# A change to a kernel

A Trainium2 kernel in raw Bass. Each change is traced through the code before it is run; then its result is given, and at the end why.

## The inputs

From the reference program:

~~~python
D_MODEL = 1024
BATCH = 1
SEQ = 512
DEPTH = 1
SSM_HEADS = 16
SSM_HEAD_DIM = 64
SSM_WIDTH = SSM_HEADS * SSM_HEAD_DIM
SSM_GROUPS = 2
SSM_STATE = 128
CONV_WIDTH = 4
CHUNK = 128
CONV_DIM = SSM_WIDTH + 2 * SSM_GROUPS * SSM_STATE
ATT_HEADS = 16
ATT_HEAD_DIM = 64
ATT_WIDTH = ATT_HEADS * ATT_HEAD_DIM
Q_BLOCK = 128
MIX_WIDTH = SSM_WIDTH + ATT_WIDTH
D_FF = 4 * D_MODEL
SPLITS = [SSM_WIDTH,
          SSM_WIDTH + CONV_DIM,
          SSM_WIDTH + CONV_DIM + SSM_HEADS,
          SSM_WIDTH + CONV_DIM + SSM_HEADS + ATT_WIDTH,
          SSM_WIDTH + CONV_DIM + SSM_HEADS + 2 * ATT_WIDTH,
          SSM_WIDTH + CONV_DIM + SSM_HEADS + 3 * ATT_WIDTH]
IN_COLS = SPLITS[-1] + ATT_HEADS
DEEPNORM_ALPHA = (2.0 * DEPTH) ** 0.25
DEEPNORM_BETA = (8.0 * DEPTH) ** -0.25
LN_EPS = 1e-5
RMS_EPS = 1e-5
CHUNK_2 = 64
N_PREV_CHUNKS = 8
BAND = N_PREV_CHUNKS + 1
D_MIX = D_MODEL
HEAD_DIM = 64
ATTN_WIDTH = D_MIX // 2
N_ATTN_HEADS = ATTN_WIDTH // HEAD_DIM
CONV_K = 3
def setup_inputs(seed=0):
    out = dict(first_inputs(seed))
    for name, value in second_inputs(seed + 1).items():
        if name != "x":
            out[name + "_2"] = value
    return out
def setup_inputs(seed=0):
    import zlib
    import numpy as np
    out = dict(_drawn_inputs(seed))
    spreads = {}
    factors = {'b_ada': 2.808,
     'conv_b': 8.0,
     'ssm_norm_w': 2.728,
     'ln1_b': 4.015,
     'ln2_b': 4.179,
     'q_norm_g_2': 8.0,
     'k_norm_g_2': 8.0,
     'rel_bias_2': 8.0}
    for name, (base, spread) in spreads.items():
        noise = np.random.default_rng([zlib.crc32(name.encode()), seed]).standard_normal(out[name].shape)
        drawn = base * np.exp(spread * noise) if base else spread * noise
        out[name] = __import__('jax').numpy.asarray(drawn.astype(out[name].dtype))
    for name, factor in factors.items():
        out[name] = (out[name] * factor).astype(out[name].dtype)
    return out
~~~

## The kernel

This version passes the check below. Parts that the changes do not touch are left out, as marked.

~~~python
from contextlib import ExitStack
import numpy as np
import concourse.bass as bass
from concourse import mybir
F32 = mybir.dt.float32
F32R = mybir.dt.float32r
ALU = mybir.AluOpType
ACT = mybir.ActivationFunctionType
AX = mybir.AxisListType.X
P = 128
S = 512
D = 1024
TB = S // P
KT = D // P
# ... lines 15 to 25 left out
FF = 4096
QUARTERS = FF // D
# ... lines 28 to 34 left out
U_XBC = 1
# ... lines 36 to 41 left out
U_WO2 = U_WO1 + 4
U_FF1 = U_WO2 + 4
QK_UNITS = tuple(range(U_QK, U_QK + 2)) + tuple(range(U_QK1, U_QK1 + 6))
U_QKV2 = U_FF1 + 8 * QUARTERS
U_CP = U_QKV2 + 6
U_WO3 = U_CP + 4
U_FF2 = U_WO3 + 4
UNITS = U_FF2 + 8 * QUARTERS
# ... lines 50 to 54 left out
N_FF1 = (6, 2)
N_QKV2 = (N_FF1[0] + 2 * QUARTERS, N_FF1[1] + 2 * QUARTERS)
N_WO3 = (N_QKV2[0] + 2, N_QKV2[1] + 1)
N_FF2 = (N_WO3[0] + 1, N_WO3[1] + 1)
P_WO2 = 1
P_FF1 = P_WO2 + 2
# ... lines 61 to 73 stand in the diff
XS_ORDER = (8, 9, 0, 2, 4, 6, 1, 3, 5, 7)
SSM_BANKS = (0, 1, 2, 3, 4, 5, 0, 1)
ADA_COL = 256
PT_BANKS = ((7, 2, 3), (1, 2, 3))
# ... lines 78 to 90 left out
        self.eng, self.sem, self.n, self.extra = eng, sem, 0, 0
# ... lines 92 to 95 left out
    def enter(self, i, per, first=0):
        self.start, self.per, self.extra = self.n, per, i * per - first * per
# ... lines 98 to 100 left out
def build(nc, x, c, w_ada, b_ada, w_in, conv_w, conv_b, dt_bias, a_log, d_skip, ssm_norm_w, f_bias,
# ... lines 102 to 104 left out
    with ExitStack() as ctx:
        def sb(name, shape, dt=F32):
            return ctx.enter_context(nc.sbuf_tensor(name, shape, dt))
        def sem(name):
            return ctx.enter_context(nc.semaphore(name))
        bank = [ctx.enter_context(nc.psum_tensor(f"bank{b}", [P, 512], F32)) for b in range(8)]
        raw = sb("raw", [P, 2, 2048])
        w_hi = sb("w_hi", [P, 2, 2048], F32R)
        w_lo = sb("w_lo", [P, 2, 2048], F32R)
# ... lines 114 to 116 left out
        a_hi, a_lo = [None] * 2, [None] * 2
        for n in (1, 0):
            a_hi[n], a_lo[n] = sb(f"a_hi{n}", [P, KT, S], F32R), sb(f"a_lo{n}", [P, KT, S], F32R)
        tmp = sb("tmp", [P, 2, S])
# ... lines 121 to 155 left out
        x1 = view(14336, TB, D)
        row = view(18432, 4, D)
        rl = view(0, 2, S)
        qkv2 = view(4096, 3, TB, 512)
# ... lines 160 to 168 left out
        ident = sb("ident", [P, P])
# ... lines 170 to 180 left out
        mod = sb("mod", [P, 80])
# ... lines 182 to 185 left out
        st = sb("st", [P, 16])
# ... lines 187 to 189 left out
        mv = sb("mv", [P, TB, 2])
        nhalf = sb("nhalf", [P, 64])
# ... lines 192 to 197 left out
        V_BADA, V_CONVW, V_CONVB, V_SSM = 0, 48, 96, 108
# ... lines 199 to 201 left out
        landed = [sem("landed0"), sem("landed1")]
        dt_hi_made, dt_made, x0_lo = sem("dt_hi_made"), sem("dt_made"), sem("x0_lo")
        w_hi_made, w_lo_made, ticks = sem("w_hi_made"), sem("w_lo_made"), sem("ticks")
        evac = [sem("evac0"), sem("evac1")]
        even_done = sem("even_done")
        turned = sem("turned")
        tile_made, a_hi_made, a_lo_made = sem("tile_made"), sem("a_hi_made"), sem("a_lo_made")
# ... lines 209 to 230 left out
        inv_made, inv_out, inv_in = sem("inv_made"), sem("inv_out"), sem("inv_in")
        band_hi, band_lo = sem("band_hi"), sem("band_lo")
        square_made, square_added, square_mm = sem("square_made"), sem("square_added"), sem("square_mm")
        s_mm, mx_made, p_made = sem("s_mm"), sem("mx_made"), sem("p_made")
# ... lines 235 to 241 stand in the diff
        rel_raw, ext_made = sem("rel_raw"), sem("ext_made")
        ext_out, rel_in, rel_made, pool_in = sem("ext_out"), sem("rel_in"), sem("rel_made"), sem("pool_in")
        rel_flip, bias_made = sem("rel_flip"), sem("bias_made")
        m_made, m_mm, out_sent = sem("m_made"), sem("m_mm"), sem("out_sent")
# ... lines 246 to 254 left out
        block = ctx.enter_context(nc.Block())
# ... lines 256 to 264 left out
        def pairs_loaded(u0):
            return sum(u <= u0 and u % 2 == u0 % 2 for u in QK_UNITS)
# ... lines 267 to 272 left out
        def own(half):
            return slice(HD * half, HD * half + HD)
        def other(half):
            return slice(HD - HD * half, P - HD * half)
        def by_query(features, side):
            return features.rearrange("p (q n) -> p q n", q=TB)[:, (slice(0, 4, 3), slice(1, 3))[side]]
# ... lines 279 to 284 stand in the diff
            return att[:, h // 2] if h < 16 else att2[:, h // 2 % 2]
        band_q, band_k = a_hi[1][:, 0:4].bitcast(F32), a_lo[1][:, 0:4].bitcast(F32)
        dt_hi = a_hi[1][:, 0].rearrange("p (k n) -> p k n", k=KT)
        dt_lo = a_lo[1][:, 0].rearrange("p (k n) -> p k n", k=KT)
        @block.sync
        def _(sp):
            def load(i, per, u0, src, k, split=True):
                if split and not (isinstance(i, int) and i * per + u0 < 3):
                    sp.wait_ge(w_lo_made, at(i, per, u0 - 1))
                sp.dma_start(raw[:, u0 % 2].rearrange("p (k n) -> p k n", k=k), src).then_inc(landed[u0 % 2], 16)
            def columns(i, per, u0, w, col, split=True):
                load(i, per, u0, w[:, :, bass.ds(col, 256)], 8, split)
# ... lines 297 to 337 left out
            def feed_forward(u0, w1, w2):
                with sp.Fori(0, QUARTERS) as i:
                    for b in range(4):
                        columns(i, 8, u0 + b, w1, at(i, D, 256 * b))
                    for b in range(4):
                        rows(i, 8, u0 + 4 + b, w2, at(i, 8, 4 * (b % 2)), 512 * (b // 2))
# ... lines 344 to 392 left out
        def _(pool):
            link = Link(pool, pool_link)
            def constants():
# ... lines 396 to 412 left out
                pool.memset(nhalf[:], -0.5).then_inc(consts, 1)
# ... lines 414 to 417 left out
            def inv_root(n, src, dst, scale, eps, signal, o=0):
                link(pool.tensor_scalar(st2[:, o:o + n], src, scale, eps, ALU.mult, ALU.add))
                pool.tensor_tensor(dst, st2[:, o:o + n], nhalf[:, 0:n], ALU.pow).then_inc(signal, 1)
            def head_root(n):
                pool.wait_ge(qk_sq, n + 1)
                part = head_rs[:, 32 * n:32 * n + 32]
                inv_root(32, part, part, 1.0 / HD, EPS2, qk_rs, 32 * n)
# ... lines 425 to 437 stand in the diff
            def save_rows():
                pool.wait_ge(scanned, 5)
                pool.dma_start(acs_d, dtf[0:16, 1, :]).then_inc(acs_out, 16)
                hi_part, rest = dtf[32:48, 3, :], dtf[32:48, 4, :]
                pool.wait_ge(w_lo_made, U_XBC + 5)
                pool.tensor_copy(hi_part.bitcast(F32R), dtf[32:48, 1, :]).then_inc(cum_hi, 1)
                pool.wait_ge(cum_hi, 1)
                pool.tensor_tensor(rest.bitcast(F32R), dtf[32:48, 1, :], hi_part, ALU.subtract).then_inc(cum_hi, 1)
                pool.wait_ge(cum_hi, 2)
                pool.dma_start(ncum_d[0], hi_part.bitcast(F32R)).then_inc(cum_out, 16)
                pool.dma_start(ncum_d[1], rest.bitcast(F32R)).then_inc(cum_out, 16)
# ... lines 449 to 490 left out
            def relative_mask():
                pool.wait_ge(rel_in, 32)
                pool.memset(relt[0:64, 0, :, 0:64], NEG).then_inc(rel_made, 1)
# ... lines 494 to 496 left out
            for part in range(4):
                if part % 2 == 0:
                    pool.wait_ge(w_hi_made, 1 + part // 2)
                cols = slice(512 * part, 512 * part + 512)
                ins = pool.tensor_tensor(w_lo[:, U_XBC % 2, cols], raw[:, U_XBC % 2, cols], w_hi[:, U_XBC % 2, cols].bitcast(F32), ALU.subtract)
# ... lines 502 to 516 left out
            def add_squares(pair):
                pool.wait_ge(square_made, pair + 1)
                if pair == 1:
                    ins = pool.tensor_tensor(square_sum, tmp[:, 0], tmp[:, 1], ALU.add)
                else:
                    pool.wait_ge(square_added, pair - 1)
                    ins = pool.tensor_tensor(square_sum, square_sum, tmp[:, pair % 2], ALU.add)
                ins.then_inc(square_added, 1)
# ... lines 525 to 537 left out
            lo(U_WO2)
            lo(U_WO2 + 1)
            rms_root(1, RMS_EPS)
            lo(U_WO2 + 2)
            load_row(1, ln1_g)
# ... lines 543 to 552 stand in the diff
                    for b in range(8):
                        lo(u0 + b + 2, i, 8)
# ... lines 555 to 573 stand in the diff
                pool.wait_ge(cp_read, 5 + n)
                link(pool.tensor_tensor(z, z, y, ALU.mult))
                link(pool.tensor_scalar(y, z, v1[:, V_CW2 + 4 + n:V_CW2 + 5 + n], None, ALU.mult))
                for lag in (1, 2):
                    w = v1[:, V_CW2 + 4 - 2 * lag + n:V_CW2 + 5 - 2 * lag + n]
                    link(pool.tensor_scalar(part[:, lag:], z[:, 0:S - lag], w, None, ALU.mult))
                    link(pool.tensor_tensor(y[:, lag:], y[:, lag:], part[:, lag:], ALU.add))
            def gate_conv(n):
                pool.wait_ge(cp_read, 7 + n)
                pool.wait_ge(a_lo_made, T_MIX + 2 + n)
                pool.tensor_tensor(tmp[:, 0], cp[:, 4 + n], cp[:, n], ALU.mult).then_inc(tile_made, 1)
            for u in range(U_CP, U_WO3):
# ... lines 586 to 595 left out
            pool.tensor_tensor(st[:, 12:16], st[:, 4:8], st[:, 4:8], ALU.mult).then_inc(r2_made, 1)
            feed_forward(U_FF2, 6)
        @block.scalar
        def _(act):
            link = Link(act, act_link)
            def hi(u0, i=0, per=0, late=0):
                act.wait_ge(landed[u0 % 2], at(i, 8 * per, 16 * (u0 // 2 + u0 % 2 + pairs_loaded(u0))))
                if not (isinstance(i, int) and i * per + u0 < 3):
                    act.wait_ge(ticks, at(i, 2 * per, 2 * u0 - 2 + late))
                act.activation(w_hi[:, u0 % 2], raw[:, u0 % 2], ACT.Copy).then_inc(w_hi_made, 1)
            def turned_hi(r0, buf, k, b, scale, bias=None):
                act.wait_ge(turned, r0 + k + 1)
                if bias is None:
                    act.activation(a_hi[buf][:, k], bank[b][:], ACT.Copy, scale=scale).then_inc(a_hi_made, 1)
# ... lines 610 to 616 stand in the diff
                    act.wait_ge(a_hi_made, t0 + k + 1)
                    if t0 + k >= 2:
                        act.wait_ge(a_lo_made, t0 + k - 1)
                    act.activation(tmp[:, k % 2], a_hi[buf][:, k].bitcast(F32), ACT.Identity, scale=-1.0, bias=bias(k)).then_inc(tile_made, 1)
                for k in range(KT):
                    turned_hi(r0, buf, k, k, scale(k), bias(k))
# ... lines 623 to 630 stand in the diff
                for t in range(TB):
                    act.wait_ge(after, n(t))
                    act.activation(junk, src[:, t], ACT.Square, accum_out=st[:, t:t + 1]).then_inc(y_sq, 1)
                    act.wait_ge(y_sq, 4 * turn + t + 1)
            def probabilities(h, src, dst):
                act.wait_ge(mx_made, h + 1)
                for q in range(TB):
                    n = (q + 1) * P
                    act.activation(dst[:, QO[q]:QO[q] + n], src(q), ACT.Exp, bias=mxs[:, h % 2, q:q + 1],
# ... lines 640 to 645 left out
            def fetch_inverse(h):
# ... lines 647 to 649 left out
                dst = inv_row if h < 16 else inv_row2
# ... lines 651 to 668 left out
            def feed_forward(u0, m0, n0, i, units):
                for b in range(2):
                    for j in range(4):
                        if j == 2:
                            hi(u0 + 2 * b + 2, i, 8)
                        elif b and j == 0:
                            hi(u0 + 3, i, 8)
                        k = 4 * b + j
                        act.wait_ge(ticks, at(i, 16, 2 * (u0 + 2 * b) + j + 1))
                        act.wait_ge(tile_made, at(i, 8, m0 + k - 1))
                        act.activation(rl[:, k % 2], bank[4 * b + j][:], ACT.Relu).then_inc(evac[b], 1)
                        act.wait_ge(evac[b], at(i, 8, 4 * n0[b] + j + 1))
                        act.activation(a_hi[1][:, k], rl[:, k % 2], ACT.Square).then_inc(a_hi_made, 1)
                for b in range(5, units):
                    hi(u0 + b, i, 8)
# ... lines 684 to 717 left out
            def copy_xs(m):
                b = XS_ORDER[m]
                act.wait_ge(xs_t, m + 1)
                dst = xs[:, b // 2, 512 * (b % 2):512 * (b % 2) + 512] if b < 8 else \
# ... lines 722 to 744 left out
            for n in range(CT):
                q = XBC_ORDER[n]
                act.wait_ge(ticks, 2 * U_XBC + n + 1)
                act.activation(xbc[:, q], bank[XBC_BANK[n % 4]][:], ACT.Identity, scale=v0[:, V_CONVW + 3 * CT + q:V_CONVW + 3 * CT + q + 1],
                               bias=v0[:, V_CONVB + q:V_CONVB + q + 1]).then_inc(tap_made, 1)
# ... lines 750 to 778 left out
            def split_hi(n, b):
# ... lines 780 to 783 left out
                for half in range(2):
                    first, second = (k_pair if n % 2 else q_pair)(pair, half)
# ... lines 786 to 811 left out
            def wo1_tile(n):
# ... lines 813 to 817 left out
                act.activation(yacc[:, t, 512 * half:512 * half + 512], bank[n % 2][:], ACT.Copy,
                               scale=st[:, 4 + t:5 + t]).then_inc(yacc_read, 1)
# ... lines 820 to 870 left out
            act.activation(st[:, 0:4], bank[2][:, 0:4], ACT.Copy).then_inc(y_sq, 4)
            act.wait_ge(ticks, 2 * U_WO1 + 7)
            hi(U_WO2)
            act.wait_ge(ticks, 2 * U_WO1 + 8)
            for n in (6, 7):
                wo1_tile(n)
            hi(U_WO2 + 1)
# ... lines 878 to 903 stand in the diff
            act.wait_ge(rel_flip, 1)
            for n in range(2):
                for half in range(2):
                    act.activation(relt[:, 1 - n, 4 * half:4 * half + 4].rearrange("p s k -> p (s k)"), bank[REL_BANKS[n][half]][:], ACT.Copy)\
                        .then_inc(bias_made, 1)
            hi(U_CP + 2)
            for n, band in enumerate((band_q, band_k)):
# ... lines 911 to 913 left out
            def mix_hi(j):
                act.wait_ge(tile_made, M_MIX + j + 1)
                act.activation(a_hi[1][:, MIX_K[j]], tmp[:, 0], ACT.Copy).then_inc(a_hi_made, 1)
            def band_high(pair):
                act.wait_ge(o_made, 16 + 2 * pair + 2)
                act.activation(a_hi[1][:, pair], att2[:, pair % 2], ACT.Copy).then_inc(band_hi, 1)
# ... lines 920 to 950 left out
            feed_forward(U_FF2, M_HID2, N_FF2, QUARTERS - 1, 8)
        @block.vector
        def _(dve):
            link = Link(dve, dve_link)
            def tile_lo(t0, m0, buf, k, i=0, per=0):
                dve.wait_ge(a_hi_made, at(i, per, t0 + 1))
                dve.tensor_tensor(a_lo[buf][:, k], tmp[:, m0 % 2], a_hi[buf][:, k].bitcast(F32), ALU.subtract)\
                    .then_inc(a_lo_made, 1)
            def tmp_free(t0, i=0, per=0):
                if not (isinstance(i, int) and i * per + t0 < 2):
                    dve.wait_ge(a_lo_made, at(i, per, t0 - 1))
            def split_affine(m0, buf, scale):
# ... lines 963 to 968 stand in the diff
                    dve.scalar_tensor_tensor(a_lo[buf][:, k0 + k], bank[banks[k]][:], scale(k), a_hi[buf][:, k0 + k].bitcast(F32),
                                             ALU.mult, ALU.subtract).then_inc(a_lo_made, 1)
            def maxima(h, src):
                if h:
                    dve.wait_ge(mx_made, h)
                for q in range(TB):
                    ins = dve.reduce_max(rinv[:, 0, q:q + 1], src(q), AX)
                link(ins)
# ... lines 977 to 990 left out
            def att_low(pair):
                dve.wait_ge(a_hi_made, T_ATT + pair + 1)
                dve.scalar_tensor_tensor(a_lo[0][:, pair], att[:, pair], v1[:, V_ATT + pair:V_ATT + pair + 1],
                                         a_hi[0][:, pair].bitcast(F32), ALU.mult, ALU.subtract).then_inc(a_lo_made, 1)
            def band_low(pair):
                dve.wait_ge(band_hi, pair + 1)
                dve.tensor_tensor(a_lo[1][:, pair], att2[:, pair % 2], a_hi[1][:, pair].bitcast(F32), ALU.subtract).then_inc(band_lo, 1)
            def half_stats(t, half):
                ins = dve.bn_stats(stat[:, 2 * t + half], x1[:, t, 512 * half:512 * half + 512])
                if half:
                    link(ins)
                    link(dve.bn_aggr(mv[:, t], stat[:, 2 * t:2 * t + 2].rearrange("p a b -> p (a b)")))
                    dve.tensor_scalar(mv[:, t, 1:2], mv[:, t, 1:2], LN_EPS, None, ALU.add).then_inc(ln_var, 1)
# ... lines 1004 to 1017 stand in the diff
                    dve.tensor_tensor(x1[:, t], x1[:, t], row[:, 2], ALU.add).then_inc(ln_made, 1)
            def wait_row(u0, p0, t, i=0, u_per=0, p_per=0):
                if t % 2 == 0:
                    dve.wait_ge(even_done, at(i, 2 * p_per, 2 * p0 + t // 2 + 1))
                else:
                    dve.wait_ge(ticks, at(i, 2 * u_per, 2 * u0 + 3 + t // 2))
            def feed_forward(u0, t0, m0, n0, p0, i, add):
                for b in range(2):
                    for j in range(4):
                        k = 4 * b + j
                        dve.wait_ge(evac[b], at(i, 8, 4 * n0[b] + j + 1))
                        tmp_free(t0 + k, i, 8)
                        dve.tensor_tensor(tmp[:, k % 2], rl[:, k % 2], rl[:, k % 2], ALU.mult).then_inc(tile_made, 1)
                        dve.wait_ge(tile_made, at(i, 8, m0 + k + 1))
                        tile_lo(t0 + k, m0 + k, 1, k, i, 8)
                for b in range(2):
                    for t in range(TB):
                        wait_row(u0 + 4 + 2 * b, p0 + b, t, i, 8, 2)
                        dve.wait_ge(evac[b], at(i, 8, 4 * (n0[b] + 1) + t))
                        add(b, t, slice(512 * b, 512 * b + 512))
            def weigh(acc, src, before, signal, middle=None, between=None):
# ... lines 1039 to 1041 left out
                for k in range(1, KT):
# ... lines 1043 to 1046 left out
                    ins = dve.scalar_tensor_tensor(acc, src(k), cact[:, k:k + 1], acc, ALU.mult, ALU.add)
# ... lines 1048 to 1054 left out
            def start():
# ... lines 1056 to 1067 left out
                for half in range(2):
                    cols = slice(1024 * half, 1024 * half + 1024)
# ... lines 1070 to 1079 left out
            def softplus(part):
# ... lines 1081 to 1099 left out
                else:
# ... lines 1101 to 1106 left out
                    for ch in range(TB):
                        cols = slice(ch * P, ch * P + P)
# ... lines 1109 to 1112 left out
            def convolve(n):
                q = XBC_ORDER[n]
                dve.wait_ge(tap_made, n + 1)
                for lag in (1, 2, 3):
                    w = V_CONVW + (3 - lag) * CT + q
                    ins = dve.scalar_tensor_tensor(xbc[:, q, lag:], bank[XBC_BANK[n % 4]][:, 0:S - lag], v0[:, w:w + 1],
# ... lines 1119 to 1137 left out
            def ssd():
# ... lines 1139 to 1160 left out
                for ch in range(TB):
# ... lines 1162 to 1169 left out
                    if ch:
                        for g in range(2):
                            part = slice(512 * g, 512 * g + 512)
                            d = e[:, 0, 8 * g:8 * g + 8].unsqueeze(2).broadcast_to([P, 8, HD])
                            ins = dve.tensor_tensor(by_head(off[:, part]), by_head(bank[2 + g][:]), d, ALU.mult)
                        link(ins)
                        link(dve.tensor_tensor(yc, off, yc, ALU.add))
                    for g in range(2):
                        part = slice(512 * g, 512 * g + 512)
                        dve.tensor_tensor(yc[:, part], bank[g][:], yc[:, part], ALU.add).then_inc(y_made, 1)
                    if ch < TB - 1:
                        if ch:
                            link(dve.tensor_tensor(by_head(prev), by_head(prev), per_head(e[:, 1]), ALU.mult))
                        for g in range(2):
                            part = slice(512 * g, 512 * g + 512)
# ... lines 1185 to 1224 left out
            def window_sums(n):
                src, at_ = cp[:, 6 + n], 0
                for lag in (1, 2) if n == 0 else (1, 2, 4, 8):
                    dst = cp[:, at_]
# ... lines 1229 to 1231 left out
            def pooling(n):
                u = cp[:, 6 + n]
                for po, place, w in ((0, 0, 2 if n == 0 else 8), (64, 1, 4 if n == 0 else 16)):
# ... lines 1235 to 1237 left out
                    ins = dve.scalar_tensor_tensor(u[h, 16:], cp[h, place, 16:], 1.0 / w, u[h, 16:], ALU.mult, ALU.subtract)
# ... lines 1239 to 1304 left out
            for t in range(TB):
                ins = dve.tensor_tensor(yacc[:, t], yacc[:, t], row[:, 0], ALU.mult)
            link(ins)
            dve.wait_ge(xre_in, 16)
            for t in range(TB):
                link(dve.scalar_tensor_tensor(yacc[:, t], xre[:, t], ALPHA, yacc[:, t], ALU.mult, ALU.add))
            dve.wait_ge(rs_made, 2)
            dve.wait_ge(g_made, 2)
            for half in range(2):
                for t in range(TB):
                    part = slice(512 * half, 512 * half + 512)
# ... lines 1316 to 1345 stand in the diff
            dve.wait_ge(ln_made, 4)
            for b in range(2):
                dve.wait_ge(evac[b], 4 * (N_FF1[b] + 2 * (QUARTERS - 1)))
            for t in range(TB):
# ... lines 1350 to 1357 stand in the diff
            def read_cp(n):
                dve.wait_ge(rrow_made, 1)
                dve.wait_ge(ticks, 2 * U_CP + n + 1)
                dve.tensor_tensor(cp[:, CP_ORDER[n]], bank[CP_BANKS[n % 2]][:], tmp[:, 1], ALU.mult).then_inc(cp_read, 1)
# ... lines 1362 to 1415 left out
            for half in range(2):
                for t in range(TB):
                    part = x1[:, t, 512 * half:512 * half + 512]
# ... lines 1419 to 1428 left out
        def _(pe):
            def three(out_, hi_a, lo_a, hi_b, lo_b, start, stop):
                pe.matmul(out_, hi_a, hi_b, start=start, stop=False)
                pe.matmul(out_, hi_a, lo_b, start=False, stop=False)
                return pe.matmul(out_, lo_a, hi_b, start=False, stop=stop)
# ... lines 1434 to 1463 left out
            def row_half(u0, b, s, act_buf, kk0, first, final, wait=None, i=0, per=0, ready=None):
# ... lines 1465 to 1467 left out
                for m, (k, t) in enumerate(order):
                    kk = kk0 + k
                    if wait and t == 0:
                        pe.wait_ge(a_lo_made, wait(kk))
                    if ready is not None and t == 0:
                        pe.wait_ge(ready, kk + 1)
                    a = slice(P * t, P * t + P)
                    w = slice(512 * k, 512 * k + 512)
                    last = three(bank[4 * s + t][:], a_hi[act_buf][:, kk, a], a_lo[act_buf][:, kk, a],
                                 w_hi[:, slot, w], w_lo[:, slot, w], first and k == 0, final and k == 3)
                    if m % 8 == 7:
                        last.then_inc(ticks, 1)
                    elif b == 1 and m % 8 == 3:
                        last.then_inc(even_done, 1)
            def row_pair(u0, s, n_use, act_buf, t0=None, i=0, per=0, uses=0, tstep=0):
                if n_use:
                    pe.wait_ge(evac[s], at(i, 4 * uses, 4 * n_use))
# ... lines 1485 to 1509 stand in the diff
                for n in (2 * d, 2 * d + 1):
                    if b == 0:
                        if d:
# ... lines 1513 to 1515 left out
                    for k in range(4):
                        a, w, kk = slice(P * (n % 4), P * (n % 4) + P), slice(512 * k, 512 * k + 512), 4 * b + k
                        last = three(bank[n % 2][:], a_hi[1][:, kk, a], a_lo[1][:, kk, a],
                                     w_hi[:, u % 2, w], w_lo[:, u % 2, w], kk == 0, kk == KT - 1)
                last.then_inc(ticks, 1)
# ... lines 1521 to 1527 left out
            def turn(src, n=KT, first=0, banks=range(KT)):
# ... lines 1529 to 1613 left out
            def products():
                pe.wait_ge(conv_act, 4)
                for b in range(2):
                    for k in range(4):
                        t, g = 2 * b + k // 2, k % 2
                        part = slice(P * t, P * t + P)
# ... lines 1620 to 1767 left out
            wo1_half(3, 1)
            pe.wait_ge(g_made, 4)
            pe.wait_ge(o_made, 16)
            pe.wait_ge(y_sq, 8)
# ... lines 1772 to 1788 stand in the diff
            for t in range(TB):
                last = pe.matmul(bank[4][:, P * t:P * t + P], st[:, 4 + t:5 + t].broadcast_to([P, P]), ident[:], start=True, stop=True)
            last.then_inc(rrow_mm, 1)
            pe.wait_ge(evac[0], 4 * N_WO3[0])
            def cp_tile(n):
                column_tile(U_CP + n // 2, n % 2, 0, bank[CP_BANKS[n % 2]][:])
            def cp_part(n, k0, k1):
                if k0 == 0:
                    if n % 2 == 0:
                        pe.wait_ge(w_lo_made, U_CP + n // 2 + 1)
                    if n in (4, 5):
                        pe.wait_ge(tile_made, M_MIX + n - 3)
# ... lines 1801 to 1804 left out
                if k1 == KT:
                    last.then_inc(ticks, 1)
# ... lines 1807 to 1879 left out
            pe.wait_ge(evac[1], 4 * N_FF2[1])
            turn(x1, 4, 0, N3_BANKS)
            row_half(U_WO3 + 2, 1, 0, 1, 0, False, True)
            pe.wait_ge(a_lo_made, T_N3 + 4)
            for t in range(TB):
                pe.wait_ge(evac[0], 4 * N_WO3[0] + t + 1)
                for k in range(4, KT):
# ... lines 1887 to 1893 stand in the diff
        "w_mlp1_2", "w_mlp2_2"]
def kernel(**inputs):
    import numpy as _np
    import concourse.bacc as _bacc
# ... lines 1898 to 1909 left out
~~~

## The check

Each version is built for the chip and then run in the instruction-level simulator with its race detector on. The run must end, and the outputs must be finite and agree with the reference within bounds. A version can fail by a data race, a semaphore race, a deadlock, NaN or inf, wrong values, a read of memory that it has not written, or a refusal by the build. The simulator fills memory that was never written with NaN and refuses most reads of bytes that still belong to an earlier tile.

## Change 1, to the kernel above

~~~diff
--- before.py
+++ after.py
@@ -61,13 +61,14 @@
 P_WO3 = P_FF1 + 2 * QUARTERS + 3
 P_FF2 = P_WO3 + 2
 T_H, T_SSM, T_ATT, T_X1 = 0, 8, 16, 24
-T_HID1 = 32
+T_HID1 = T_X1 + 16
 T_N2 = T_HID1 + 32
-T_MIX = T_N2 + 8
+T_MIX = T_N2 + 16
 T_N3 = T_MIX + 4
 T_HID2 = T_N3 + 8
-M_H, M_X1, M_HID1, M_N2, M_MIX, M_HID2 = 0, 8, 16, 48, 56, 60
-R_H, R_SSM, R_X1, R_N2, R_N3 = 0, 8, 16, 24, 32
+M_H, M_X1, M_HID1, M_N2, M_MIX, M_HID2 = 0, 8, 24, 56, 72, 76
+R_H, R_SSM, R_X1, R_N2, R_N3 = 0, 8, 16, 32, 48
+LN_ITEMS = [(pair, 4 * half + k) for half in range(2) for pair in range(2) for k in range(4)]
 XS_BANKS = (4, 5)
 XBC_BANK = (1, 2, 3, 0)
 XBC_ORDER = (8, 9, 10, 11, 0, 1, 2, 3, 4, 5, 6, 7)
@@ -235,7 +236,7 @@
         pt_t, pt_made, o_mm, o_made = sem("pt_t"), sem("pt_made"), sem("o_mm"), sem("o_made")
         rows_in, g_mm, g_made, xre_in, acc0 = sem("rows_in"), sem("g_mm"), sem("g_made"), sem("xre_in"), sem("acc0")
         cp_read, rrow_mm, rrow_made, r2_made, xhat_made = sem("cp_read"), sem("rrow_mm"), sem("rrow_made"), sem("r2_made"), sem("xhat_made")
-        ln_shift, xhat_last = sem("ln_shift"), sem("xhat_last")
+        ln_shift, xhat_last, lo_part = sem("ln_shift"), sem("xhat_last"), sem("lo_part")
         ln_var, ln_rs, ln_made, sum_made = sem("ln_var"), sem("ln_rs"), sem("ln_made"), sem("sum_made")
         band_in = [sem("band_in0"), sem("band_in1")]
         qk_sq, qk_rs, qk_made, q2_t, q2_made = sem("qk_sq"), sem("qk_rs"), sem("qk_made"), sem("q2_t"), sem("q2_made")
@@ -279,6 +280,12 @@
         def inverse_rows(h, side):
             rows_ = (inv_row if h < 16 else inv_row2)[own(h % 2)]
             return rows_.rearrange("p (n q) -> p q n", q=TB)[:, (slice(0, 4, 3), slice(1, 3))[side]]
+        def tokens(pair):
+            return slice(256 * pair, 256 * pair + 256)
+        def turned_item(pair, k):
+            return bank[4 + 2 * pair + k % 2][:, 256 * (k % 4 // 2):256 * (k % 4 // 2) + 256]
+        def rest_item(j):
+            return tmp[:, j // 2 % 2, 256 * (j % 2):256 * (j % 2) + 256]
         def value_out(side):
             return bank[3][own(side), 256:512].rearrange("p (q n) -> p q n", q=2)
         def att_pair(h):
@@ -425,13 +432,27 @@
             def rms_root(turn, eps):
                 pool.wait_ge(y_sq, 4 * turn + 4)
                 inv_root(4, st[:, 0:4], st[:, 4:8], 1.0 / D, eps, rs_made)
-            def ln_root(turn):
-                for t in range(TB):
-                    pool.wait_ge(ln_var, 4 * turn + t + 1)
-                    pool.tensor_tensor(st[:, 8 + t:9 + t], mv[:, t, 1:2], nhalf[:, 0:1], ALU.pow).then_inc(ln_rs, 1)
-            def lo(u0, i=0, per=0):
+            def ln_root(turn, t):
+                pool.wait_ge(ln_var, 4 * turn + t + 1)
+                pool.tensor_tensor(st[:, 8 + t:9 + t], mv[:, t, 1:2], nhalf[:, 0:1], ALU.pow).then_inc(ln_rs, 1)
+            def both_parts(u0):
+                pool.wait_ge(landed[u0 % 2], 16 * (u0 // 2 + u0 % 2 + pairs_loaded(u0)))
+                pool.wait_ge(ticks, 2 * u0 - 2)
+                for part in range(4):
+                    cols = slice(512 * part, 512 * part + 512)
+                    ins = pool.tensor_copy(w_hi[:, u0 % 2, cols], raw[:, u0 % 2, cols])
+                    if part == 0:
+                        ins.then_inc(w_hi_made, 1)
+                        pool.wait_ge(w_hi_made, u0 + 1)
+                    else:
+                        link(ins)
+                    ins = pool.tensor_tensor(w_lo[:, u0 % 2, cols], raw[:, u0 % 2, cols], w_hi[:, u0 % 2, cols].bitcast(F32), ALU.subtract)
+                    ins.then_inc(lo_part if part < 3 else w_lo_made, 1)
+            def lo(u0, i=0, per=0, turn=None):
                 pool.wait_ge(w_hi_made, at(i, per, u0 + 1))
                 for part in range(4):
+                    if part == 3 and turn is not None:
+                        ln_root(turn, 0)
                     cols = slice(512 * part, 512 * part + 512)
                     last = pool.tensor_tensor(w_lo[:, u0 % 2, cols], raw[:, u0 % 2, cols], w_hi[:, u0 % 2, cols].bitcast(F32), ALU.subtract)
                 last.then_inc(w_lo_made, 1)
@@ -543,10 +564,10 @@
             load_row(2, ln1_b)
             pool_weights()
             lo(U_WO2 + 3)
-            lo(U_WO2 + 4)
-            ln_root(0)
-            pool.wait_ge(xhat_last, 2)
-            lo(U_FF1 + 1)
+            lo(U_WO2 + 4, turn=0)
+            for t in range(1, TB):
+                ln_root(0, t)
+            both_parts(U_FF1 + 1)
             pool.memset(yacc, 0.0).then_inc(acc0, 1)
             def feed_forward(u0, n_last):
                 with pool.Fori(0, QUARTERS - 1) as i:
@@ -555,19 +576,20 @@
                 for b in range(n_last):
                     lo(u0 + 8 * (QUARTERS - 1) + b + 2)
             relative_tiles()
-            feed_forward(U_FF1, 7)
-            ln_root(1)
-            pool.wait_ge(xhat_last, 4)
-            relative_mask()
-            lo(U_QKV2 + 1)
+            feed_forward(U_FF1, 6)
+            lo(U_QKV2, turn=1)
+            for t in range(1, TB):
+                ln_root(1, t)
             load_row(1, ln2_g)
             load_row(2, ln2_b)
+            both_parts(U_QKV2 + 1)
+            relative_mask()
             lo(U_QKV2 + 2)
             rms_root(2, EPS2)
             lo(U_QKV2 + 3)
+            lo(U_QKV2 + 4)
             head_root(0)
-            for u in range(U_QKV2 + 4, U_CP):
-                lo(u)
+            lo(U_QKV2 + 5)
             head_root(1)
             def short_conv(n):
                 z, y, part = cp[:, 2 + n], cp[:, 4 + n], view(1536, S)
@@ -610,7 +632,7 @@
                 else:
                     act.activation(a_hi[buf][:, k], bank[b][:], ACT.Identity, scale=scale, bias=bias).then_inc(a_hi_made, 1)
             def normalize(turn, t):
-                act.wait_ge(ln_shift, 3 * turn + t + 1)
+                act.wait_ge(ln_shift, 2 * turn + t + 1)
                 act.activation(x1[:, t], x1[:, t], ACT.Identity, scale=st[:, 8 + t:9 + t], bias=st2[:, 4 + t:5 + t]).then_inc(xhat_made, 1)
             def turned_affine(r0, t0, buf, scale, bias):
                 def rest(k):
@@ -623,8 +645,21 @@
                     if k:
                         rest(k - 1)
                 rest(KT - 1)
-            def read_rows(u0, s, dst, scale=None):
-                for t in range(TB):
+            def affine_items(r0, t0, scale, bias, js):
+                def rest(j):
+                    pair, k = LN_ITEMS[j]
+                    act.wait_ge(a_hi_made, t0 + j + 1)
+                    act.wait_ge(a_lo_made, t0 + max(j - 3, 0))
+                    act.activation(rest_item(j), a_hi[0][:, k, tokens(pair)].bitcast(F32), ACT.Identity, scale=-1.0, bias=bias(k)).then_inc(tile_made, 1)
+                for j in js:
+                    pair, k = LN_ITEMS[j]
+                    act.wait_ge(turned, r0 + j // 4 * 4 + 3 + j % 2)
+                    if j % 4 >= 2:
+                        act.wait_ge(a_lo_made, t0 + j - 1)
+                    act.activation(a_hi[0][:, k, tokens(pair)], turned_item(pair, k), ACT.Identity, scale=scale(k), bias=bias(k)).then_inc(a_hi_made, 1)
+                    rest(j)
+            def read_rows(u0, s, dst, scale=None, ts=range(TB)):
+                for t in ts:
                     act.wait_ge(ticks, 2 * u0 + 3 + t // 2)
                     act.activation(dst(t), bank[4 * s + t][:], ACT.Copy, scale=scale(t) if scale else 1.0).then_inc(evac[s], 1)
             def squares(turn, src, junk, after, n):
@@ -878,26 +913,29 @@
             hi(U_WO2 + 2)
             hi(U_WO2 + 3)
             hi(U_WO2 + 4)
-            for t in range(TB - 1):
+            for t in range(2):
                 normalize(0, t)
-            hi(U_FF1 + 1)
-            turned_affine(R_X1, T_X1, 0, lambda k: mod[:, 48 + k:49 + k], lambda k: mod[:, 56 + k:57 + k])
+            affine_items(R_X1, T_X1, lambda k: mod[:, 48 + k:49 + k], lambda k: mod[:, 56 + k:57 + k], range(16))
             with act.Fori(0, QUARTERS - 1) as i:
                 feed_forward(U_FF1, M_HID1, N_FF1, i, 10)
             feed_forward(U_FF1, M_HID1, N_FF1, QUARTERS - 1, 9)
-            for t in range(TB - 1):
+            for t in range(2):
                 normalize(1, t)
-            hi(U_QKV2 + 1)
-            turned_affine(R_N2, T_N2, 0, lambda k: mod[:, 64 + k:65 + k], lambda k: mod[:, 72 + k:73 + k])
+            for js in (range(12), range(12, 16)):
+                affine_items(R_N2, T_N2, lambda k: mod[:, 64 + k:65 + k], lambda k: mod[:, 72 + k:73 + k], js)
+                if js[0] == 0:
+                    hi(U_QKV2 + 2)
             junk = view(10240, D)
-            hi(U_QKV2 + 2)
             squares(2, x1, junk, ln_made, lambda t: 4 + t + 1)
+            hi(U_QKV2 + 3)
             act.wait_ge(rs_made, 3)
             for n in range(3):
                 if n:
-                    hi(U_QKV2 + 2 * n + 1)
                     hi(U_QKV2 + 2 * n + 2)
-                read_rows(U_QKV2 + 2 * n, n % 2, lambda t: qkv2[:, n, t], lambda t: st[:, 4 + t:5 + t])
+                for pair in range(2):
+                    if n == 1 and pair:
+                        hi(U_QKV2 + 5)
+                    read_rows(U_QKV2 + 2 * n, n % 2, lambda t: qkv2[:, n, t], lambda t: st[:, 4 + t:5 + t], (2 * pair, 2 * pair + 1))
             act.wait_ge(rrow_mm, 1)
             act.activation(tmp[:, 1], bank[4][:], ACT.Copy).then_inc(rrow_made, 1)
             hi(U_CP + 1)
@@ -963,6 +1001,10 @@
                 for k in range(KT):
                     dve.wait_ge(tile_made, m0 + k + 1)
                     dve.scalar_tensor_tensor(a_lo[buf][:, k], bank[k][:], scale(k), tmp[:, k % 2], ALU.mult, ALU.add).then_inc(a_lo_made, 1)
+            def split_item(j, m0, scale):
+                pair, k = LN_ITEMS[j]
+                dve.wait_ge(tile_made, m0 + j + 1)
+                dve.scalar_tensor_tensor(a_lo[0][:, k, tokens(pair)], turned_item(pair, k), scale(k), rest_item(j), ALU.mult, ALU.add).then_inc(a_lo_made, 1)
             def split_turned(t0, buf, scale, banks, k0=0):
                 for k in range(len(banks)):
                     dve.wait_ge(a_hi_made, t0 + k + 1)
@@ -1004,14 +1046,24 @@
             def shift(turn, t):
                 dve.wait_ge(ln_rs, 4 * turn + t + 1)
                 dve.scalar_tensor_tensor(st2[:, 4 + t:5 + t], mv[:, t, 0:1], -1.0, st[:, 8 + t:9 + t], ALU.mult, ALU.mult).then_inc(ln_shift, 1)
-            def normalize_last(turn):
-                t = TB - 1
-                dve.wait_ge(ln_rs, 4 * turn + TB)
-                for half in range(2):
-                    part = x1[:, t, 512 * half:512 * half + 512]
-                    dve.tensor_scalar(part, part, mv[:, t, 0:1], st[:, 8 + t:9 + t], ALU.subtract, ALU.mult).then_inc(xhat_last, 1)
+            def normalize_half(turn, t, half):
+                dve.wait_ge(ln_rs, 4 * turn + t + 1)
+                part = x1[:, t, 512 * half:512 * half + 512]
+                dve.tensor_scalar(part, part, mv[:, t, 0:1], st[:, 8 + t:9 + t], ALU.subtract, ALU.mult).then_inc(xhat_last, 1)
+            def last_tokens(turn, m0, scale):
+                split_item(0, m0, scale)
+                half_stats(TB - 1, 1)
+                split_item(1, m0, scale)
+                normalize_half(turn, 2, 0)
+                normalize_half(turn, 3, 0)
+                split_item(2, m0, scale)
+                split_item(3, m0, scale)
+                normalize_half(turn, 2, 1)
+                normalize_half(turn, 3, 1)
+                for j in range(4, 16):
+                    split_item(j, m0, scale)
             def gain(turn):
-                dve.wait_ge(turned, (R_X1, R_N2)[turn] + 8)
+                dve.wait_ge(turned, (R_X1, R_N2)[turn] + 16)
                 dve.wait_ge(rows_in, 32 * turn + 32)
                 for t in range(TB):
                     link(dve.tensor_tensor(x1[:, t], x1[:, t], row[:, 1], ALU.mult))
@@ -1316,30 +1368,31 @@
                     wait_row(U_WO2 + 2 * half, P_WO2 + half, t)
                     dve.scalar_tensor_tensor(x1[:, t, part], bank[4 * half + t][:], st[:, 4 + t:5 + t], row[:, 0, part],
                                              ALU.mult, ALU.mult).then_inc(evac[half], 1)
-                    if half and t >= 2:
-                        shift(0, 2 * t - 4)
+                    if half and t == 2:
+                        shift(0, 1)
                     dve.wait_ge(evac[half], 4 * N_WO2[half] + t + 1)
                     dve.tensor_tensor(x1[:, t, part], x1[:, t, part], yacc[:, t, part], ALU.add).then_inc(sum_made, 1)
-                    if half and t == 2:
-                        shift(0, 1)
+                    if half and t == 1:
+                        shift(0, 0)
                     dve.wait_ge(sum_made, 4 * half + t + 1)
-                    half_stats(t, half)
-            normalize_last(0)
-            split_affine(M_X1, 0, lambda k: mod[:, 48 + k:49 + k])
+                    if not half or t < TB - 1:
+                        half_stats(t, half)
+            last_tokens(0, M_X1, lambda k: mod[:, 48 + k:49 + k])
             gain(0)
             dve.wait_ge(acc0, 1)
             def accumulate(b, t, part):
                 dve.tensor_tensor(yacc[:, t, part], bank[4 * b + t][:], yacc[:, t, part], ALU.add).then_inc(evac[b], 1)
             def accumulate_last(b, t, part):
                 dve.tensor_tensor(x1[:, t, part], bank[4 * b + t][:], row[:, 3, part], ALU.mult).then_inc(evac[b], 1)
-                if b and t >= 2:
-                    shift(1, 2 * t - 4)
+                if b and t == 2:
+                    shift(1, 1)
                 dve.wait_ge(evac[b], 4 * (N_FF1[b] + 2 * QUARTERS - 1) + t + 1)
                 dve.tensor_tensor(x1[:, t, part], x1[:, t, part], yacc[:, t, part], ALU.add).then_inc(sum_made, 1)
-                if b and t == 2:
-                    shift(1, 1)
+                if b and t == 1:
+                    shift(1, 0)
                 dve.wait_ge(sum_made, 8 + 4 * b + t + 1)
-                half_stats(t, b)
+                if not b or t < TB - 1:
+                    half_stats(t, b)
             with dve.Fori(0, QUARTERS - 1) as i:
                 feed_forward(U_FF1, T_HID1, M_HID1, N_FF1, P_FF1, i, accumulate)
             dve.wait_ge(g_made, 4)
@@ -1350,8 +1403,7 @@
                 link(dve.tensor_tensor(yacc[:, t], yacc[:, t], row[:, 3], ALU.mult))
                 link(dve.scalar_tensor_tensor(yacc[:, t], x1[:, t], ALPHA, yacc[:, t], ALU.mult, ALU.add))
             feed_forward(U_FF1, T_HID1, M_HID1, N_FF1, P_FF1, QUARTERS - 1, accumulate_last)
-            normalize_last(1)
-            split_affine(M_N2, 0, lambda k: mod[:, 64 + k:65 + k])
+            last_tokens(1, M_N2, lambda k: mod[:, 64 + k:65 + k])
             gain(1)
             pool_counts()
             head_norm()
@@ -1485,25 +1537,76 @@
                 for b in range(2):
                     wait = None if t0 is None else lambda kk: at(i, tstep, t0 + kk + 1)
                     row_half(u0, b, s, act_buf, 4 * b, b == 0, b == 1, wait, i, per)
-            def turn_blocks(turn, n0):
-                def block(t, half):
+            def turn_pair(turn, pair, half):
+                for t in (2 * pair, 2 * pair + 1):
+                    if half == 0:
+                        if pair == 0:
+                            pe.wait_ge(xhat_made, 2 * turn + t + 1)
+                        else:
+                            pe.wait_ge(xhat_last, 4 * turn + t - 1)
+                    elif pair:
+                        pe.wait_ge(xhat_last, 4 * turn + t + 1)
                     for k in range(4 * half, 4 * half + 4):
-                        last = pe.transpose(bank[k][:, P * t:P * t + P], x1[:, t, P * k:P * k + P], ident[:])
-                        if t == TB - 1:
+                        last = pe.transpose(turned_item(pair, k)[:, P * (t % 2):P * (t % 2) + P], x1[:, t, P * k:P * k + P], ident[:])
+                        if t % 2:
                             last.then_inc(turned, 1)
+            def turn_behind(turn, t0, n0, j):
+                if j == 1:
+                    pe.wait_ge(evac[1], 4 * n0[1])
+                    turn_pair(turn, 1, 0)
+                elif j == 3:
+                    pe.wait_ge(a_lo_made, t0 + 4)
+                    turn_pair(turn, 0, 1)
+                elif j == 7:
+                    turn_pair(turn, 1, 1)
+            def first_turned(turn, n0):
+                pe.wait_ge(evac[1], 4 * n0[1] - 2)
+                turn_pair(turn, 0, 0)
                 pe.wait_ge(evac[0], 4 * n0[0])
-                for t in range(2):
-                    pe.wait_ge(xhat_made, 3 * turn + t + 1)
-                    block(t, 0)
-                pe.wait_ge(evac[1], 4 * n0[1])
-                for t in range(2):
-                    block(t, 1)
-                pe.wait_ge(xhat_made, 3 * turn + 3)
-                block(2, 0)
-                block(2, 1)
+            def wait_part(u0, turn, part):
+                if part < 3:
+                    pe.wait_ge(lo_part, 3 * turn + part + 1)
+                else:
+                    pe.wait_ge(w_lo_made, u0 + 1)
+            def first_columns():
+                first_turned(0, N_FF1)
                 for half in range(2):
-                    pe.wait_ge(xhat_last, 2 * turn + half + 1)
-                    block(TB - 1, half)
+                    for n0 in (0, 2):
+                        u = U_FF1 + n0 // 2
+                        if half == 0 and n0 == 0:
+                            pe.wait_ge(w_lo_made, u + 1)
+                        for j in range(8 * half, 8 * half + 8):
+                            pair, k = LN_ITEMS[j]
+                            if n0 == 0:
+                                pe.wait_ge(a_lo_made, T_X1 + j + 1)
+                            elif pair == 0 and k % 2 == 0:
+                                wait_part(u, 0, k // 2)
+                            for n in (n0, n0 + 1):
+                                w = slice(256 * k + P * (n % 2), 256 * k + P * (n % 2) + P)
+                                last = three(bank[n][:, tokens(pair)], w_hi[:, u % 2, w], w_lo[:, u % 2, w],
+                                             a_hi[0][:, k, tokens(pair)], a_lo[0][:, k, tokens(pair)], j == 0, j == 15)
+                                if j == 15:
+                                    last.then_inc(ticks, 1)
+                            if n0 == 0:
+                                turn_behind(0, T_X1, N_FF1, j)
+            def first_rows():
+                first_turned(1, N_QKV2)
+                for j, (pair, k) in enumerate(LN_ITEMS):
+                    u = U_QKV2 + k // 4
+                    if j == 0:
+                        pe.wait_ge(w_lo_made, u + 1)
+                    elif k >= 4 and pair == 0:
+                        wait_part(u, 1, k - 4)
+                    pe.wait_ge(a_lo_made, T_N2 + j + 1)
+                    for t in (2 * pair, 2 * pair + 1):
+                        a, w = slice(P * t, P * t + P), slice(512 * (k % 4), 512 * (k % 4) + 512)
+                        last = three(bank[t][:], a_hi[0][:, k, a], a_lo[0][:, k, a], w_hi[:, u % 2, w], w_lo[:, u % 2, w],
+                                     k == 0, k == KT - 1)
+                        if k % 4 == 3 and t % 2:
+                            last.then_inc(ticks, 1)
+                        elif k == 7:
+                            last.then_inc(even_done, 1)
+                    turn_behind(1, T_N2, N_QKV2, j)
             def wo1_half(d, b):
                 u = U_WO1 + 2 * (d // 2) + b
                 pe.wait_ge(w_lo_made, u + 1)
@@ -1772,17 +1875,18 @@
             pe.wait_ge(yacc_read, 8)
             row_pair(U_WO2, 0, N_WO2[0], 0, T_ATT)
             row_pair(U_WO2 + 2, 1, N_WO2[1], 0)
-            turn_blocks(0, N_FF1)
-            def feed_forward(u0, t_act, t0, n0):
-                with pe.Fori(0, QUARTERS) as i:
-                    for b in range(2):
+            def feed_forward(u0, t_act, t0, n0, i, first=False):
+                for b in range(2):
+                    if first and b == 0:
+                        first_columns()
+                    else:
                         column_pair(u0 + 2 * b, b, n0[b], 0, t_act if b == 0 else None, i=i, per=8, uses=2)
-                    for b in range(2):
-                        row_pair(u0 + 4 + 2 * b, b, n0[b] + 1, 1, t0 if b == 0 else None, i=i, per=8, uses=2, tstep=8)
-            feed_forward(U_FF1, T_X1, T_HID1, N_FF1)
-            turn_blocks(1, N_QKV2)
-            pe.wait_ge(a_lo_made, T_N2 + 4)
-            row_pair(U_QKV2, 0, N_QKV2[0], 0, T_N2)
+                for b in range(2):
+                    row_pair(u0 + 4 + 2 * b, b, n0[b] + 1, 1, t0 if b == 0 else None, i=i, per=8, uses=2, tstep=8)
+            feed_forward(U_FF1, None, T_HID1, N_FF1, 0, True)
+            with pe.Fori(1, QUARTERS) as i:
+                feed_forward(U_FF1, None, T_HID1, N_FF1, i)
+            first_rows()
             row_pair(U_QKV2 + 2, 1, N_QKV2[1], 0)
             row_pair(U_QKV2 + 4, 0, N_QKV2[0] + 1, 0)
             pe.wait_ge(evac[1], 4 * N_WO3[1])
@@ -1887,7 +1991,8 @@
                     last = pe.transpose(bank[N3_BANKS[k]][:, P * t:P * t + P], x1[:, t, P * k:P * k + P], ident[:])
                     if t == TB - 1:
                         last.then_inc(turned, 1)
-            feed_forward(U_FF2, T_N3, T_HID2, N_FF2)
+            with pe.Fori(0, QUARTERS) as i:
+                feed_forward(U_FF2, T_N3, T_HID2, N_FF2, i)
 _INS = ["x", "c", "w_ada", "b_ada", "w_in", "conv_w", "conv_b", "dt_bias", "a_log", "d_skip", "ssm_norm_w", "f_bias",
         "attn_norm_w", "w_out", "ln1_g", "ln1_b", "w_ff_in", "w_ff_out", "ln2_g", "ln2_b", "norm1_g_2", "w_in_2",
         "q_norm_g_2", "k_norm_g_2", "rel_bias_2", "conv_w_2", "pool_w_2", "pool_scale_2", "w_out_2", "norm2_g_2",
~~~

### Trace

1. Hunks in order.
 - Constants: T_X1 and T_N2 get 16 items, as do M_X1, M_N2, R_X1 and R_N2. LN_ITEMS is new.
 - New semaphore `lo_part`. Helpers `tokens`, `turned_item` (banks 4..7, half-bank columns) and `rest_item` (quarters of `tmp`).
 - Pool: `ln_root` per token block, `both_parts` (w_hi and w_lo of one unit), `lo(turn=)`, and reordered QKV2 work.
 - ACT: `normalize` for t=0,1, `affine_items`, `read_rows(ts)`, moved `hi` calls.
 - DVE: `split_item`, `normalize_half`, `last_tokens`, moved `shift`, `gain` at +16.
 - PE: `turn_pair`, `turn_behind`, `first_columns`, `first_rows`, quarter 0 unrolled, later quarters in `Fori(1, QUARTERS)`.

2. Constants. T_HID1=40, T_N2=72, T_MIX=88; M_HID1=24, M_N2=56, M_MIX=72, M_HID2=76; R_N2=32, R_N3=48. `affine_items` makes 16 a_hi and 16 tile increments and `split_item` 16 a_lo. `turn_pair` makes four `turned` increments per call, with four calls per turn. The totals agree.

3. Transposes and their readers. Groups run (pair 0, half 0), (1,0), (0,1), (1,1), which is the LN_ITEMS order. k=0 and k=2 share a bank, and item 0 waits for `turned` r0+3, so k=2 is finished too; item 1 waits for r0+4.
 - Do ACT and DVE collide on a bank? Item 2 is in item 0's bank, and `if j % 4 >= 2: act.wait_ge(a_lo_made, t0 + j - 1)` waits for item 0's split. Item 3 waits likewise for item 1.
 - Pair 0 half 1 rewrites banks 4,5 after `pe.wait_ge(a_lo_made, t0 + 4)`. Pair 1 half 1 follows j=7, whose matmuls waited for eight splits.
 - First entry: `evac[1]` >= 4*2-2 = 6 frees banks 4,5, and 8 frees 6,7. The Trainium skill's bank-collision rule is met.

4. Accumulation in `first_columns`. Start is true only at j=0, tokens 0..255 of bank n. Item 4 writes columns 256..511 with start false. The Trainium skill's PSUM page says the first matmul clears bits over the whole 2 KiB bank, so item 4 overwrites, and items 8 and 12 add. The result is correct. `first_rows` starts each bank t at k=0.

5. `tmp` quarters. Items 0..3 take four distinct places and item 4 returns to the first after `a_lo_made` >= t0+1. Item 15 waits for t0+12, that is, item 11. Closed.

6. Deadlock around the split of token 3? DVE calls shift 0 at t=1 and shift 1 at t=2. Pool supplies `ln_rs` 1 within `lo(..., turn=)`, whose `hi` needs only ticks up to the second-to-last unit. ACT normalizes 0 and 1, PE turns pair 0, ACT makes items 0 and 1. DVE splits 0, takes the stats of t=3, splits 1 and then normalizes the halves after `ln_rs` 3 and 4. PE at j=1 waits for `xhat_last` 1 and 2, at j=7 for 3 and 4. Item 2 needs only pair 0's transposes. No cycle.

7. The `xhat_last` waits removed from Pool. The `yacc` memset must follow DVE's sums. `ln_root(0, 3)` waits for `ln_var` 4, which DVE raises after all sums. Closed. `gain` rewrites x1 after all 16 `turned`. Closed.

8. `both_parts(U_FF1 + 1)`, semaphore `w_hi_made`. ACT's last increment brings it to U_FF1+1; Pool's copy of part 0 brings it to U_FF1+2, and Pool waits for that value. Can ACT's next increment, `hi(U_FF1+2)`, meet the wait instead? It needs ticks 2*U_FF1+2. Those come at j=15 of n0=0, in half 1. Before that PE runs n0=2 in half 0, with `wait_part` 0 and 1 on `lo_part`, which Pool raises after its wait. Ordered.

9. `both_parts(U_QKV2 + 1)`, same question. ACT's feed-forward ends with `hi(U_QKV2)`, so the count is U_QKV2+1. Pool does `pool.tensor_copy(...)`, `ins.then_inc(w_hi_made, 1)` and `pool.wait_ge(w_hi_made, u0 + 1)`, value U_QKV2+2. ACT's next increment is `hi(U_QKV2 + 2)`, placed after items 0..11.
 - Its ticks wait is 2*(U_QKV2+2)-2 = 2*U_QKV2+2. In `first_rows` ticks rise at `k % 4 == 3 and t % 2`: j=3 (t=1), then j=7 (t=3). So j=7 meets it.
 - Before j=7, PE waits for `w_lo_made` U_QKV2+1, which is the previous unit. The `wait_part` calls begin only with `k >= 4 and pair == 0`, that is, j=8.
 - Its landed wait: the load of U_QKV2+2 waits in `load` for `w_lo_made` >= U_QKV2+1, again before `both_parts`.
 - Items 8..11 need the pair 0 half 1 transposes, sent after j=3, and DVE splits. None touches `lo_part`.
 - The last Pool event this chain needs is `ln_root(1, 3)`; after it Pool still has two `load_row` calls and `both_parts`.
 So ACT's increment has no order with Pool's increment and wait. If ACT is first, Pool's wait is met by the wrong increment, and the subtraction may read w_hi part 0 before the copy lands.

10. Could something unseen order them? The body of `load_row` and SP's surrounding lines are left out, but the printed `load` and `hi` carry no such wait. In likely timing Pool's 512-column copy comes well before ACT's twelfth item, so the values would probably come out right; the missing order remains.

11. Remaining places. `first_rows` raises `even_done` at k=7 for t=0 and 2, and ticks 3 and 4 at j=11 and 15, as `read_rows` expects. Pool's unit sequence runs to 31 with n_last=6, then U_QKV2, U_QKV2+1 and on through U_QKV2+5. ACT's `hi(U_QKV2 + 5)` between row pairs needs ticks 2*U_QKV2+8, from units +2 and +3, whose lo parts Pool makes before `head_root(0)`. No stall.

12. Weighing. Banks, counts and data flow close. One fault stands: the second use of `both_parts` shares `w_hi_made` with ACT's next `hi`, and the order that `lo_part` gave in the first use is absent. A detector that judges order rather than timing should report a semaphore race there. The doubt is whether it reports an increment that in the simulated timing arrives late.

Verdict before the run: it fails with a semaphore race (chance of passing: 36 in 100).

### Result

The version failed with a semaphore race.

~~~text
SemaphoreRace: Activation (I-2140) increments semaphore 105:w_hi_made from 65 to 66 and is not ordered after Pool (I-794)'s wait for it >= 65, which can be met by Pool (I-792) (incremented it to 65) and also by this update: on hardware the wait may pass after either.
~~~

## Trying a fix

Step 9 found it: Pool I-792 is the part 0 copy in `both_parts(U_QKV2 + 1)`, I-794 the wait for 65 = U_QKV2+2, and Activation I-2140 the increment to 66 in `hi(U_QKV2 + 2)`. ACT needs Pool's post-wait signal, `lo_part` 4.

~~~diff
--- before.py
+++ after.py
@@ -925,4 +925,5 @@
                 affine_items(R_N2, T_N2, lambda k: mod[:, 64 + k:65 + k], lambda k: mod[:, 72 + k:73 + k], js)
                 if js[0] == 0:
+                    act.wait_ge(lo_part, 4)
                     hi(U_QKV2 + 2)
             junk = view(10240, D)
~~~

Pool raises `lo_part` to 4 only after its wait for 65, so ACT's 66 follows that wait. The first `both_parts` raises three, and later `lo_part` increments follow the counted ones on Pool. Pool needs earlier ticks and a load gated by earlier units, so no cycle appears. The main risks are a left-out wait in `load_row` and another race that this first report hid. Chance of passing: 84 in 100.

The patched version passed the check.

The run confirms that `act.wait_ge(lo_part, 4)` gives the missing order and closes no cycle; the patched version was not run on a chip. It cures the fault, though waiting for 4 also holds ACT until Pool's part 0 subtraction, slightly more than the copy's own order requires. The sentence that ACT needs Pool's post-wait signal was too strict: an order after Pool's increment to 65, as from a wait in ACT for `w_hi_made` of at least 65, would also be enough by the rule. The first use, at U_FF1+1, needs no such line.

## Why change 1 failed

The rule behind the message is that a wait for at least a count must not be meetable by an update that is ordered neither after the wait nor after the increments it counts. In the earlier kernel ACT made this unit itself through `hi(U_QKV2 + 1)`, and Pool's `lo` only waited, so every increment of `w_hi_made` in the printed lines came from one engine; the making of the first units is left out.

On a chip the count is ambiguous too, but harm is unclear. Copy and subtraction cover the same partitions, so the same Q7 cores; the GPSIMD page documents stale reads only across different cores. Not run.

The trace in hindsight. The forecast of a semaphore race was right. Step 9 decided it, and step 8's contrast also holds on recount: PE awaits `lo_part` 1 and 2 before j=15 of n0=0 gives ACT its ticks. The result settles the doubt in steps 10 and 12: the checker judged order, although the simulated run had Pool's increment first. Step 10 noted the unprinted `load_row` body; the message confirms that it supplied no order. The patched version passed, so no second fault lay behind this one in the check.

To carry over. When a second engine starts to increment a counting semaphore and then waits on its own count, check at each call site that the first engine's next increment is ordered behind that wait or behind the increments that it counts; a gate that holds at one site may be reached too late at another.
